# A change to a kernel

A Trainium2 kernel in raw Bass. Each change is traced through the code before it is run; then its result is given, and at the end why.

## The inputs

From the reference program:

~~~python
D_MODEL = 2048
BATCH = 1
SEQ = 256
DEPTH = 1
GLA_HEADS = 4
GLA_DK = D_MODEL // 2
GLA_DV = D_MODEL
GLA_HK = GLA_DK // GLA_HEADS
GLA_HV = GLA_DV // GLA_HEADS
GLA_RANK = 16
GLA_TAU = 16.0
GLA_CHUNK = 64
FOX_HEADS = 16
FOX_HD = D_MODEL // FOX_HEADS
FOX_BLOCK = 128
FOX_W = FOX_HEADS * FOX_HD
D_FF = 4 * D_MODEL
N_MOD = 6
EPS = 1e-6
IN_SIZES = (GLA_DK, GLA_DK, GLA_DV, GLA_DV, GLA_RANK,
            FOX_W, FOX_W, FOX_W, FOX_HEADS,
            D_MODEL, D_MODEL)
D_IN = 2 * GLA_DK + 2 * GLA_DV + GLA_RANK + 3 * FOX_W + FOX_HEADS + 2 * D_MODEL
kernel_name = "hybrid_gla_fox_adaln_block"
_drawn_inputs = setup_inputs
def setup_inputs(seed: int = 0) -> dict:
    key = jax.random.key(seed)
    ks = jax.random.split(key, 20)
    f32 = jnp.float32
    nrm = lambda k, shape, s: jax.random.normal(k, shape, f32) * s
    D = D_MODEL
    return {
        "x": nrm(ks[0], (BATCH, SEQ, D), 1.0),
        "c": nrm(ks[1], (BATCH, D), 1.0),
        "w_ada": nrm(ks[2], (DEPTH, D, N_MOD * D), 0.5 * D ** -0.5),
        "b_ada": nrm(ks[3], (DEPTH, N_MOD * D), 0.01),
        "g_norm1": 1.0 + nrm(ks[4], (DEPTH, D), 0.05),
        "w_in": nrm(ks[5], (DEPTH, D, D_IN), D ** -0.5),
        "w_gla_a_up": nrm(ks[6], (DEPTH, GLA_RANK, GLA_DK), GLA_RANK ** -0.5),
        "b_gla_a": 1.0 + nrm(ks[7], (DEPTH, GLA_DK), 0.5),
        "g_gla_out": 1.0 + nrm(ks[8], (DEPTH, GLA_HV), 0.05),
        "b_fox_f": 2.0 + nrm(ks[9], (DEPTH, FOX_HEADS), 1.0),
        "w_proj_gla": nrm(ks[10], (DEPTH, GLA_DV, D), GLA_DV ** -0.5),
        "w_proj_fox": nrm(ks[11], (DEPTH, FOX_W, D), FOX_W ** -0.5),
        "w_out": nrm(ks[12], (DEPTH, D, D), D ** -0.5),
        "g_norm2": 1.0 + nrm(ks[13], (DEPTH, D), 0.05),
        "w_ff1": nrm(ks[14], (DEPTH, D, D_FF), D ** -0.5),
        "w_ff2": nrm(ks[15], (DEPTH, D_FF, D), D_FF ** -0.5),
        "g_final": 1.0 + nrm(ks[16], (D,), 0.05),
    }
def setup_inputs(seed=0):
    import zlib
    import numpy as np
    out = dict(_drawn_inputs(seed))
    spreads = {}
    factors = {'b_ada': 3.465, 'g_norm1': 4.654, 'g_gla_out': 8.0, 'g_norm2': 8.0}
    for name, (base, spread) in spreads.items():
        noise = np.random.default_rng([zlib.crc32(name.encode()), seed]).standard_normal(out[name].shape)
        drawn = base * np.exp(spread * noise) if base else spread * noise
        out[name] = __import__('jax').numpy.asarray(drawn.astype(out[name].dtype))
    for name, factor in factors.items():
        out[name] = (out[name] * factor).astype(out[name].dtype)
    return out
~~~

## The kernel

This version passes the check below. Parts that the changes do not touch are left out, as marked.

~~~python
import concourse.bass as bass
from concourse import mybir
F32 = mybir.dt.float32
F32R = mybir.dt.float32r
ACT = mybir.ActivationFunctionType
ALU = mybir.AluOpType
AX_X = mybir.AxisListType.X
P = 128
D = 2048
S = 256
TT = S // P
KT = D // P
NB = 512
KU = 2
UG = KT // KU
LEAD = 3
RING = 4
# ... lines 18 to 20 left out
CH = 64
NC = S // CH
RANK = 16
TAU = 16.0
FH, FD = 16, 128
FSC = FD ** -0.5
GSC = HK ** -0.5
C_GQ, C_GK, C_GV, C_GG, C_LOW = 0, 1024, 2048, 4096, 6144
C_FQ, C_FK, C_FV, C_FL, C_GA, C_GB = 6160, 8208, 10256, 12304, 12320, 14368
# ... lines 30 to 34 left out
ADA0 = 8
def lay_out_phases():
    g, u, e, w, a, b = 1, ADA0 * UG + 1, 0, 0, ADA0, 0
    for ph in (FOX, GLA, MIX, OUT, FF):
        ph.update(g0=g, u0=u, e0=e, w0=w, a0=a, b0=b, nu=ph["n"] + len(ph["ada"]), na=len(ph["ada"]) // UG)
# ... lines 40 to 49 left out
        ph.update(pos_g=pos_g, pos_a=pos_a)
# ... lines 51 to 57 left out
def build(nc, x, c, w_ada, b_ada, g_norm1, w_in, w_gla_a_up, b_gla_a, g_gla_out, b_fox_f,
# ... lines 59 to 72 left out
    raw = [new(f"raw{i}", [P, KU, NB]) for i in range(RING)]
    whi = [new(f"whi{i}", [P, KU, NB], F32R) for i in range(RING)]
    wlo = [new(f"wlo{i}", [P, KU, NB], F32R) for i in range(RING)]
    hT = new("hT", [P, KT, 2, S], F32R)
# ... lines 77 to 79 left out
    x_in = at("x_in", [P, TT, D], r1)
    xT = at("xT", [P, KT, S], r1)
    ncrow = at("ncrow", [1, FH, S], r1)
    xn = at("xn", [P, TT, D], r1 + 16384)
# ... lines 84 to 127 left out
    ident = new("ident", [P, P])
    ones = new("ones", [P, P])
# ... lines 130 to 132 left out
    acc = new("acc", [P, 2, NB])
    bi = new("bi", [P, NB])
    gout = new("gout", [P, HV])
    modc = new("modc", [P, 4, KT])
    gcol = new("gcol", [P, 2, KT])
    cond = new("cond", [P, KT])
    vrow = at("vrow", [2 * KT, P], gs)
# ... lines 140 to 146 left out
    ps = [nc.alloc_psum_tensor(f"ps{i}", [P, 512], F32) for i in range(8)]
# ... lines 148 to 154 left out
    s_bi = nc.alloc_semaphore("s_bi")
# ... lines 156 to 159 left out
    s_small = nc.alloc_semaphore("s_small")
# ... lines 161 to 164 left out
    s_vt = nc.alloc_semaphore("s_vt")
    s_gcol = nc.alloc_semaphore("s_gcol")
    s_ce = nc.alloc_semaphore("s_ce")
    s_cd = nc.alloc_semaphore("s_cd")
    s_cond = nc.alloc_semaphore("s_cond")
    s_nss = nc.alloc_semaphore("s_nss")
    s_nms = nc.alloc_semaphore("s_nms")
    s_ny = nc.alloc_semaphore("s_ny")
    s_nr = nc.alloc_semaphore("s_nr")
    s_xna = nc.alloc_semaphore("s_xna")
# ... lines 175 to 180 stand in the diff
    s_hl = nc.alloc_semaphore("s_hl")
    s_hi = nc.alloc_semaphore("s_hi")
    s_lo = nc.alloc_semaphore("s_lo")
    s_pe = nc.alloc_semaphore("s_pe")
    s_ada = nc.alloc_semaphore("s_ada")
    s_modmm = nc.alloc_semaphore("s_modmm")
    s_mod = nc.alloc_semaphore("s_mod")
# ... lines 188 to 239 left out
    s_raw = [nc.alloc_semaphore(f"s_raw{i}") for i in range(RING)]
    w_ada_v = w_ada[0].rearrange("(p k) n -> p k n", k=KT)
    w_in_v = w_in[0].rearrange("(k p) n -> p k n", p=P)
# ... lines 243 to 253 left out
    def g_no(ph, it, g):
        return it * ph["n"] + (ph["g0"] + g)
    def u_slot(ph, pos):
        return (ph["u0"] + pos) % RING
    def landed(ph, it, pos):
        return it * (16 * ph["nu"] // RING) + 16 * ((ph["u0"] + pos) // RING + 1)
    def events(ph, it, e=0):
        return it * ph["ev"] + (ph["e0"] + e)
    def turned(ph, it, w=0):
        return it * ph["tr"] + (ph["w0"] + w)
    def bank_done(eng, ph, it, g, b, j, banks):
        if j == banks - 1:
            eng.wait_ge(s_pe, g_no(ph, it, g) + 1)
        else:
            eng.wait_ge(s_bank, it * ph["bk"] + (ph["b0"] + b + j + 1))
    def ada_no(ph, it, a=0):
        return it * ph["na"] + (ph["a0"] + a)
    with nc.Block() as block:
# ... lines 272 to 279 stand in the diff
                if mm == 0:
                    if isinstance(ag, int) and ag == 0:
                        pass
                    else:
                        sp.wait_ge(s_ada, ag * (2 * UG) - (2 * UG - 2))
# ... lines 285 to 306 stand in the diff
                    src[ph["pos_g"][g]] = ("g", g)
                for k, pos in enumerate(ph["pos_a"]):
                    src[pos] = ("a", k)
# ... lines 310 to 325 stand in the diff
                        load_ada(ada_no(ph, it, k // UG), freed, us, k % UG, ada_col[k // UG])
                    else:
                        load(*source(k, us, freed), freed, us)
            def phase(ph, make):
                if ph["its"] == 1:
                    body(ph, 0, *make(0))
# ... lines 332 to 334 left out
                with sp.Fori(1 if ph is FOX else 0, ph["its"]) as it:
                    body(ph, it, *make(it))
            def snap(v):
                return v if isinstance(v, int) else sp.snap(v)
            def fox(it):
                cols = [snap(it * NB + cc) for cc in (C_FQ, C_FK, C_FV)]
                return (lambda g, us, _: (raw[us][:], w_in_v[:, KU * (g % UG):KU * (g % UG) + KU,
                                                    bass.ds(cols[g // UG], NB)]),
                        [snap(it * NB + 3 * D)])
            def gla(it):
                qk = [snap(it * HK + C_GQ), snap(it * HK + C_GK)]
                cols = [None, snap(it * NB + C_GG), snap(it * NB + C_GV)]
# ... lines 347 to 353 left out
            def mix(it):
                n0 = snap(it * NB)
                cols = [snap(it * NB + C_GB), n0, snap(it * NB + C_GA), n0]
# ... lines 357 to 363 left out
            def ff(it):
                cols = [snap(it * D + NB * n) for n in range(4)]
                rows = [snap(it * KT + KU * n) for n in range(UG)]
                def source(g, us, freed):
                    r = raw[us]
                    if g < 4 * UG:
                        return r[:], wf1_v[:, KU * (g % UG):KU * (g % UG) + KU, bass.ds(cols[g // UG], NB)]
                    n = g // UG - 4
                    return r[:], wf2_v[:, bass.ds(rows[g % UG], KU), NB * n:NB * n + NB]
# ... lines 373 to 375 left out
            phase(MIX, mix)
            phase(OUT, wout)
            phase(FF, ff)
            for t in range(TT):
                sp.wait_ge(s_yo, t + 1)
                sp.dma_start(out_v[:, t, :], y_out[:, t, :]).then_inc(s_out, 16)
# ... lines 382 to 387 stand in the diff
            nc.gpsimd.memset(neghalf[:], -0.5)
            nc.gpsimd.memset(mhi[:], BIG)
            nc.gpsimd.memset(mlo[:], -BIG)
            nc.gpsimd.memset(tri[:], 1.0)
            nc.gpsimd.memset(tri16[:], 1.0 / TAU)
            nc.gpsimd.memset(fm[:], 0.0)
# ... lines 394 to 396 left out
            nc.gpsimd.affine_select(out=ident[:], in_=ident[:], compare_op=ALU.not_equal, fill=1.0, base=0,
# ... lines 398 to 402 left out
                nc.gpsimd.affine_select(out=fm[:, b * P:b * P + P], in_=fm[:, b * P:b * P + P],
                                        compare_op=ALU.is_ge, fill=-1e30, base=0,
                                        pattern=[[-1, P]], channel_multiplier=1).then_inc(s_mask, 1)
            pool.wait_ge(s_mask, 6)
            nc.gpsimd.memset(tri16[0:CH, CH:P], 0.0).then_inc(s_mask, 1)
            def norm_pow(r):
# ... lines 409 to 417 stand in the diff
                pool.wait_ge(s_gms, h + 1)
                nc.gpsimd.tensor_tensor(nst[:, 2, :], nst[:, 1, :], neghalf[:], ALU.pow).then_inc(s_gy, 1)
            norm_pow(1)
            norm_pow(2)
        @block.scalar
        def _(act):
            act.dma_start(cond[:], c[0].rearrange("(p k) -> p k", k=KT)).then_inc(s_c, 16)
            act.dma_start(vrow[0:KT, :], g_norm1[0].rearrange("(k n) -> k n", n=P)).then_inc(s_vrow, 16)
            act.dma_start(vrow[KT:2 * KT, :], g_norm2[0].rearrange("(k n) -> k n", n=P)).then_inc(s_vrow, 16)
            act.dma_start(x_in[:], x_v).then_inc(s_x, 16)
            act.dma_start(gout[:], g_gla_out[0].partition_broadcast(P)).then_inc(s_gout, 16)
            act.dma_start(wup[0:RANK, :, :], w_gla_a_up[0].rearrange("r (a n) -> r a n", n=NB)).then_inc(s_wup, 16)
            act.dma_start(wup[RANK:RANK + 1, :, :], b_gla_a[0:1].rearrange("r (a n) -> r a n", n=NB)).then_inc(s_wup, 16)
            act.dma_start(bf[32:32 + FH, :], b_fox_f[0].rearrange("(h a) -> h a", a=1)).then_inc(s_bf, 16)
            act.wait_ge(s_c, 16)
            nc.scalar.activation(ctmp[:], cond[:], ACT.Exp, scale=-1.0).then_inc(s_ce, 1)
            def norm_squares(r, src):
                for t in range(TT):
                    nc.scalar.activation(xn[:, t, :], src[:, t, :], ACT.Square,
                                         accum_out=nst[:, 0, t:t + 1]).then_inc(s_nss, 1)
            def norm_rows(r, src):
                act.wait_ge(s_nr, 4 * r + 4)
                nc.scalar.activation(xn[:, 1, :], src[:, 1, :], ACT.Copy,
                                     scale=nst[:, 5, 1:2]).then_inc(s_xna, 1)
            def norm_evac(r):
                act.wait_ge(s_xna, r + 1)
                for n in range(8):
                    t, b = n // 4, n % 4
                    act.wait_ge(s_xt, 8 * r + n + 1)
# ... lines 447 to 452 stand in the diff
                    nc.scalar.activation(dst[:, k, 0, :], xT[:, k, :], ACT.Copy).then_inc(s_hh, 1)
            def prep(ph, it, g):
                pos = ph["pos_g"][g]
                us, gs_ = u_slot(ph, pos), g_slot(ph, g)
                act.wait_ge(s_raw[us], landed(ph, it, pos))
                act.wait_ge(s_pe, g_no(ph, it, g) - (RING - 1))
                nc.scalar.activation(whi[gs_][:], raw[us][:], ACT.Copy).then_inc(s_hi, 1)
            def turn(ph, it, g, e, b, scale=1.0, banks=(0, 1, 2, 3)):
                for j, bank in enumerate(banks):
                    bank_done(act, ph, it, g, b, j, len(banks))
                    need = events(ph, it, e) if j == 0 else events(ph, it, e + j - 1)
                    if not (isinstance(need, int) and need <= 0):
                        act.wait_ge(s_evac, need)
                    nc.scalar.activation(tmp[:, j % 2, :], ps[bank][:, S:2 * S], ACT.Copy,
# ... lines 467 to 478 left out
            def fox_turned(n, j):
# ... lines 480 to 482 left out
                nc.scalar.activation(pT[:], ps[5][:, 0:3 * P], ACT.Copy).then_inc(s_ptc, 1)
# ... lines 484 to 489 left out
            def gla_attn(h):
# ... lines 491 to 495 left out
                for p0, p1, c0, c1 in ((0, CH, 0, 3 * P), (CH, P, CH, 2 * P), (CH, P, 2 * P + CH, 3 * P)):
                    nc.scalar.activation(amf[p0:p1, c0:c1], a3[p0:p1, c0:c1], ACT.Copy).then_inc(s_at, 1)
            def gla_squares(h):
                act.wait_ge(s_go, h + 1)
                if not (isinstance(h, int) and h == 0):
# ... lines 501 to 504 left out
            def take(ph, it, g, b, banks, dst, func, used, each):
                if not isinstance(it, int):
# ... lines 507 to 510 left out
            def gate_sigmoid(it, e):
                act.wait_ge(s_evac, events(MIX, it, e))
                nc.scalar.activation(gz[:], gz[:], ACT.Sigmoid).then_inc(s_gz, 1)
            def run(ph, it, steps, last=None):
                for g in range(ph["n"]):
                    if g + LEAD < (last or ph["n"] + LEAD):
# ... lines 517 to 531 stand in the diff
            def small_turn():
                act.wait_ge(s_pe, 1)
                nc.scalar.activation(tsm[:], ps[4][0:CH, S:2 * S], ACT.Copy).then_inc(s_sma, 1)
            def small_log():
                f = slice(32, 32 + FH)
                act.wait_ge(s_fz, 1)
# ... lines 538 to 552 left out
            def decay_evac():
                for b in range(4):
                    act.wait_ge(s_bt, b + 1)
                    nc.scalar.activation(bT[:, 2 * b:2 * b + 2, :],
                                         ps[4 + b][:].rearrange("p (a n) -> p a n", a=2),
                                         ACT.Copy).then_inc(s_btd, 1)
# ... lines 559 to 597 left out
            act.wait_ge(s_pe, g_no(MIX, 4, 0))
            for b in range(4):
                act.wait_ge(s_m, 12 * (b + 1))
                nc.scalar.activation(hT[:, 4 * b:4 * b + 4, 0, :], mT[:, 4 * b:4 * b + 4, :],
                                     ACT.Copy).then_inc(s_cvh, 1)
# ... lines 603 to 611 left out
            def ff_up(it, n):
                turn(FF, it, UG * n + UG - 1, 4 * n, 3 * n)
                for j in range(4):
                    a_no = it * 16 + (4 * n + j)
                    act.wait_ge(s_act, a_no + 1)
                    nc.scalar.activation(oaT[:, 4 * n + j, 0, :], t5[:, j % 2, S:2 * S], ACT.Copy).then_inc(s_acth, 1)
            def ff_steps(it):
                return {UG * n + UG - 1: [lambda n=n: ff_up(it, n)] for n in range(4)}
            with act.Fori(0, 3) as it:
                run(FF, it, ff_steps(it))
            run(FF, 3, ff_steps(3), last=FF["n"])
# ... lines 623 to 625 left out
        def _(dve):
            V = nc.vector
            dve.wait_ge(s_ce, 1)
            V.tensor_scalar(ctm2[:], ctmp[:], 1.0, None, ALU.add).then_inc(s_cd, 1)
            dve.wait_ge(s_cd, 1)
            V.reciprocal(ctmp[:], ctm2[:]).then_inc(s_cd, 1)
# ... lines 632 to 638 stand in the diff
                if mm == 0:
                    dve.wait_ge(s_bi, ag * 16 + 16)
                    if not (isinstance(ag, int) and ag == 0):
                        dve.wait_ge(s_modmm, ag)
                else:
                    dve.wait_ge(s_ada, ag * (2 * UG) + 2 * mm)
                for h in range(2):
                    k = 2 * mm + h
                    if k == 1:
                        i = V.tensor_scalar(acc[:, h, :], raw[us][:, h, :], cond[:, k:k + 1], None, ALU.mult)
                    else:
                        i = V.scalar_tensor_tensor(acc[:, h, :], raw[us][:, h, :], cond[:, k:k + 1],
                                                   bi[:] if k == 0 else acc[:, h, :], ALU.mult, ALU.add)
                    i.then_inc(s_ada, 1)
            def mod_cols(ag, col):
                dve.wait_ge(s_modmm, ag + 1)
                flat = modc[:].rearrange("p a k -> p (a k)")
                V.tensor_scalar(flat[:, bass.ds(col, 4)], ps[7][:, 0:4], 1.0, None, ALU.mult).then_inc(s_mod, 1)
            def mod_row(ag, dst, col):
                dve.wait_ge(s_modmm, ag + 1)
                V.tensor_scalar(dst[:, bass.ds(col, NB)], ps[7][:], 1.0, None, ALU.mult).then_inc(s_mod, 1)
            def norm_mean(count, s_in, out_sem, n):
                dve.wait_ge(s_in, count)
                V.tensor_scalar(nst[:, 1, :], nst[:, 0, :], 1.0 / n, EPS, ALU.mult, ALU.add).then_inc(out_sem, 1)
            def newton(s_seed, count, s_own, before):
                y, t1, t2, r_ = (nst[:, n, :] for n in (2, 3, 4, 5))
                dve.wait_ge(s_seed, count)
                V.tensor_tensor(t1, y, y, ALU.mult).then_inc(s_own, 1)
                dve.wait_ge(s_own, before + 1)
                V.tensor_tensor(t2, t1, nst[:, 1, :], ALU.mult).then_inc(s_own, 1)
                dve.wait_ge(s_own, before + 2)
                V.tensor_scalar(t1, t2, -0.5, 1.5, ALU.mult, ALU.add).then_inc(s_own, 1)
                dve.wait_ge(s_own, before + 3)
                V.tensor_tensor(r_, y, t1, ALU.mult).then_inc(s_own, 1)
                dve.wait_ge(s_own, before + 4)
            def norm_rows(r, src):
                newton(s_ny, r + 1, s_nr, 4 * r)
                V.tensor_scalar(xn[:, 0, :], src[:, 0, :], nst[:, 5, 0:1], None, ALU.mult).then_inc(s_xnd, 1)
# ... lines 677 to 683 stand in the diff
                        V.tensor_scalar(xT[:, k, :], xT[:, k, :], gcol[:, r, k:k + 1],
                                        modc[:, 2 * r, k:k + 1], ALU.mult, ALU.add).then_inc(s_ap, 1)
                    if k > 0:
                        dve.wait_ge(s_hh, KT * r + k)
                        V.tensor_tensor(dst[:, k - 1, 1, :], xT[:, k - 1, :],
                                        dst[:, k - 1, 0, :].bitcast(F32), ALU.subtract).then_inc(s_hl, 1)
            def lo(count, us, gs_):
                dve.wait_ge(s_hi, count)
                V.tensor_tensor(wlo[gs_][:], raw[us][:], whi[gs_][:].bitcast(F32),
# ... lines 693 to 714 stand in the diff
                ada_at = {s_: k for k, s_ in enumerate(ph["ada"])}
                for g in range(ph["n"]):
                    if g + LEAD < (last or ph["n"] + LEAD):
                        prep(ph, it, g + LEAD)
                    for step in steps.get(g, ()):
                        step()
                    if g in ada_at:
                        k = ada_at[g]
                        pos = ph["pos_a"][k]
                        ada(ada_no(ph, it, k // UG), k % UG, u_slot(ph, pos), landed(ph, it, pos))
            def join(ph, it, e, w, dst, scale=1.0, banks=(0, 1, 2, 3)):
                for j, bank in enumerate(banks):
                    dve.wait_ge(s_tmp, turned(ph, it, w + j) + 1)
                    if scale == 1.0:
                        i = V.tensor_tensor(dst(j), ps[bank][:, 0:S], tmp[:, j % 2, :], ALU.add)
# ... lines 730 to 734 left out
            def small_join():
                dve.wait_ge(s_sma, 1)
                V.tensor_tensor(sm[:], ps[4][0:CH, 0:S], tsm[:], ALU.add).then_inc(s_smd, 1)
                dve.wait_ge(s_smd, 1)
                dve.wait_ge(s_init, 2)
                V.tensor_copy(gl[0:RANK, :], sm[0:RANK, :]).then_inc(s_gl, 1)
                dve.wait_ge(s_bf, 16)
                V.tensor_scalar(sm[f, :], sm[f, :], bf[f, 0:1], None, ALU.add).then_inc(s_fz, 1)
# ... lines 743 to 748 left out
            def log_sigmoids():
                dve.wait_ge(s_fa, 3)
                dve.wait_ge(s_fz, 2)
                V.tensor_tensor(zm[f, :], zm[f, :], ab[f, :], ALU.subtract).then_inc(s_lf, 1)
                dve.wait_ge(s_aza, 6)
                dve.wait_ge(s_azd, 4)
                V.tensor_tensor(la[:], lm[:], la[:], ALU.subtract).then_inc(s_la, 1)
            def forget_cols():
                dve.wait_ge(s_ft, 1)
                V.tensor_copy(lft[:], ps[7][:, 0:TT * FH].rearrange("p (t h) -> p t h", t=TT)).then_inc(s_lft, 1)
            def forget_cums():
# ... lines 760 to 762 left out
                V.tensor_scalar(nct[:], ps[6][0:FH, 0:S], -1.0, None, ALU.mult).then_inc(s_fcd, 1)
            halves = (slice(0, P), slice(P, 3 * P))
            def fox_scores(n, j):
                dve.wait_ge(s_qk, n + 1)
                for b, sl in enumerate(halves):
                    V.scalar_tensor_tensor(fs[:, j % 2, sl], ps[4][:, sl], cumc[:, b, bass.ds(n, 1)],
                                           fm[:, sl], ALU.add, ALU.add).then_inc(s_S, 1)
# ... lines 770 to 776 left out
            def fox_out(n, j):
                dve.wait_ge(s_pv, n + 1)
                o = ps[6][:, 0:S]
                V.tensor_scalar(obT[:, bass.ds(n, 1), 0, :], o, 1.0, None, ALU.mult).then_inc(s_ob, 1)
                dve.wait_ge(s_ob, n * 2 + 1)
                V.tensor_tensor(obT[:, bass.ds(n, 1), 1, :], o,
                                obT[:, bass.ds(n, 1), 0, :].bitcast(F32), ALU.subtract).then_inc(s_ob, 1)
# ... lines 784 to 791 left out
            def gla_decays(h):
                bh = bT[:, bass.ds(h * 2, 2), :]
                V.tensor_scalar(qd[:], bh, 1.0, None, ALU.mult).then_inc(s_bh, 1)
                dve.wait_ge(s_bh, h * 2 + 1)
                q4 = qd[:].rearrange("p a (c t) -> p (a c) t", t=CH)
                V.tensor_tensor(kd[:].rearrange("p a (c t) -> p (a c) t", t=CH),
                                q4[:, :, CH - 1:CH].broadcast_to([P, 2 * NC, CH]), q4,
                                ALU.subtract).then_inc(s_bh, 1)
            def gla_decayed(h):
                dve.wait_ge(s_e, h * 3 + 3)
                V.tensor_tensor(qd[:], gq[:], ep[:], ALU.mult).then_inc(s_qd, 1)
                V.tensor_tensor(ki[:], gk[:], ki[:], ALU.mult).then_inc(s_qd, 1)
                V.tensor_tensor(kd[:], gk[:], kd[:], ALU.mult).then_inc(s_qd, 1)
                dve.wait_ge(s_qd, h * 5 + 1)
                last = ep[:].rearrange("p a (c t) -> p a c t", t=CH)[:, :, :, CH - 1:CH]
# ... lines 807 to 811 left out
                V.tensor_tensor(qv2[:], qv1[:, :, 1, :], last[:, :, 1, :].broadcast_to([P, 2, CH]),
                                ALU.mult).then_inc(s_qd, 1)
# ... lines 814 to 819 left out
            def gla_out(h):
# ... lines 821 to 823 left out
                for t in range(TT):
                    V.scalar_tensor_tensor(ot[:, t, :], ps[5 + t][:], nst[:, 5, t:t + 1], gout[:],
                                           ALU.mult, ALU.mult).then_inc(s_ot, 1)
                for t in range(TT):
                    dve.wait_ge(s_ot, h * 4 + (t + 1))
                    V.tensor_tensor(ot[:, t, :], ot[:, t, :], gg[:, t, :], ALU.mult).then_inc(s_ot, 1)
                dve.wait_ge(s_ot, h * 4 + 4)
            def gla_split(h, t):
# ... lines 832 to 834 left out
                V.tensor_scalar(hi, o, 1.0, None, ALU.mult).then_inc(s_oa, 1)
                dve.wait_ge(s_oa, h * 4 + (2 * t + 1))
                V.tensor_tensor(oaT[:, bass.ds(h * 4, 4), 1, t * P:t * P + P], o, hi.bitcast(F32),
                                ALU.subtract).then_inc(s_oa, 1)
# ... lines 839 to 856 left out
            def gated(it, e, x_, add):
                done = (lambda j: it * 12 + (4 + 2 * j if add else j))
                for j in range(4):
                    dve.wait_ge(s_tmp, turned(MIX, it, e + j) + 1)
                    V.tensor_tensor(mt[:, j % 2, :], ps[j][:, 0:S], tmp[:, j % 2, :], ALU.add).then_inc(s_evac, 1)
                    dve.wait_ge(s_evac, events(MIX, it, e + j) + 1)
                    dve.wait_ge(s_gz, x_ + 1)
                    row = mT[:, bass.ds(it * 4 + j, 1), :]
                    if not add:
                        V.tensor_tensor(row, mt[:, j % 2, :], gz[:, j, :], ALU.mult).then_inc(s_m, 1)
                    else:
                        V.tensor_tensor(mt[:, j % 2, :], mt[:, j % 2, :], gz[:, j, :], ALU.mult).then_inc(s_m, 1)
                        dve.wait_ge(s_m, done(j) + 1)
                        V.tensor_tensor(row, row, mt[:, j % 2, :], ALU.add).then_inc(s_m, 1)
# ... lines 871 to 887 left out
            for b in range(4):
                dve.wait_ge(s_cvh, b + 1)
                V.tensor_tensor(hT[:, 4 * b:4 * b + 4, 1, :], mT[:, 4 * b:4 * b + 4, :],
                                hT[:, 4 * b:4 * b + 4, 0, :].bitcast(F32), ALU.subtract).then_inc(s_cvl, 1)
            def residual(ph, it, g, e, b, n, gate, land):
                cols = slice(NB * n, NB * n + NB)
                for t in range(TT):
                    bank_done(dve, ph, it, g, b, t, TT)
                    V.tensor_tensor(t5[:, t, :], ps[2 * (n % 2) + t][:], gate[:, cols], ALU.mult).then_inc(s_evac, 1)
                if land:
                    dve.wait_ge(s_xl, 16)
                for t in range(TT):
                    dve.wait_ge(s_evac, events(ph, it, e + t) + 1)
                    V.tensor_tensor(xl[:, t, cols], xl[:, t, cols], t5[:, t, :], ALU.add).then_inc(s_x2, 1)
# ... lines 902 to 906 left out
            def ff_up(it, n):
                def lo_of(j):
                    a_no = it * 16 + (4 * n + j)
                    dve.wait_ge(s_acth, a_no + 1)
                    V.tensor_tensor(oaT[:, 4 * n + j, 1, :], t5[:, j % 2, S:2 * S],
                                    oaT[:, 4 * n + j, 0, :].bitcast(F32), ALU.subtract).then_inc(s_actl, 1)
                for j in range(4):
# ... lines 914 to 917 left out
                    V.scalar_tensor_tensor(t5[:, j % 2, S:2 * S], t5[:, j % 2, 0:S], 0.0, t5[:, j % 2, 0:S],
                                           ALU.max, ALU.mult).then_inc(s_act, 1)
# ... lines 920 to 927 left out
            with dve.Fori(0, 3) as it:
                run(FF, it, ff_steps(it))
            run(FF, 3, ff_steps(3), last=FF["n"])
            norm_mean(6, s_nss, s_nms, D)
            newton(s_ny, 3, s_nr, 8)
            dve.wait_ge(s_gfin, 16)
            for t in range(TT):
                V.scalar_tensor_tensor(y_out[:, t, :], xl[:, t, :], nst[:, 5, t:t + 1], gfin[:],
                                       ALU.mult, ALU.mult).then_inc(s_yo, 1)
        @block.tensor
        def _(pe):
# ... lines 939 to 948 stand in the diff
                                     start=(h == 0), stop=(h == 1))
                i.then_inc(s_modmm, 1)
            def mod_row(ag):
                pe.wait_ge(s_ada, ag * (2 * UG) + 2 * UG)
                pe.wait_ge(s_mod, ag)
# ... lines 954 to 969 stand in the diff
                    if not (isinstance(need, int) and need <= 0):
                        pe.wait_ge(s_evac, need)
                return wait
            def turned_unit(ph, it, g, e, src, ready, deltas=(-3, -2, -1, 0)):
                g_ = g % UG
                sl = g_slot(ph, g)
                pe.wait_ge(s_lo, g_no(ph, it, g) + 1)
                free = banks_free(ph, it, e, deltas)
                first, final = g_ == 0, g_ == UG - 1
                order = [(j, k) for j in range(4) for k in range(KU)]
                if not first and not final:
                    order = [(j, k) for k in range(KU) for j in range(4)]
                for j, k in order:
                    kt = KU * g_ + k
                    if first and k == 0:
# ... lines 985 to 988 left out
                    T.matmul(ps[j][:], whi[sl][:, k, w], src[:, kt, :, :], start=(kt == 0), stop=False,
                             skip_group_check=True)
# ... lines 991 to 995 left out
            def head_unit(it, g, e, deltas):
                g_, b0 = g % 4, 2 * (g // 4)
                sl = g_slot(GLA, g)
                pe.wait_ge(s_lo, g_no(GLA, it, g) + 1)
                free = banks_free(GLA, it, e, deltas)
                for j in range(2):
                    if g_ == 0:
                        free(j)
                    for k in range(4):
                        kt = 4 * g_ + k
# ... lines 1006 to 1013 left out
            def token_unit(ph, it, g, e, src, bank, ready, deltas=(-3, -2)):
                g_ = g % UG
                sl = g_slot(ph, g)
                pe.wait_ge(s_lo, g_no(ph, it, g) + 1)
                free = banks_free(ph, it, e, deltas)
                first, final = g_ == 0, g_ == UG - 1
                order = [(t, k) for t in range(TT) for k in range(KU)]
                for t, k in order:
                    kt = KU * g_ + k
                    if first and k == 0:
                        free(t)
                    if ready:
                        ready(kt)
                    tok = slice(t * P, t * P + P)
                    for n, (hl, w) in enumerate(((0, whi), (0, wlo), (1, whi))):
                        i = T.matmul(ps[bank + t][:], src[:, kt, hl, tok], w[sl][:, k, :],
                                     start=(kt == 0 and n == 0), stop=(kt == KT - 1 and n == 2))
                    if final and k == KU - 1 and (t, k) != order[-1]:
                        i.then_inc(s_bank, 1)
                i.then_inc(s_pe, 1)
# ... lines 1034 to 1045 stand in the diff
            for k in range(KT):
                pe.wait_ge(s_hl, k + 1)
                T.matmul(ps[4][0:CH, :], sh[:, k, :], hT[:, k, :, :], start=(k == 0), stop=False,
                         skip_group_check=True)
                i = T.matmul(ps[4][0:CH, 0:S], sl_[:, k, :], hT[:, k, 0, :], start=False, stop=(k == KT - 1),
                             skip_group_check=True)
            i.then_inc(s_pe, 1)
            def decay_logits():
# ... lines 1054 to 1056 left out
                pe.wait_ge(s_mod, ADA0)
                for n in range(4):
                    t, a = n // 2, n % 2
                    T.matmul(ps[4 + n][:], gl[:, t * P:t * P + P], wup[:, a, :], start=True,
# ... lines 1061 to 1069 left out
            def forget_sums():
# ... lines 1071 to 1077 left out
                T.matmul(ps[6][0:FH, P:S], lft[:, 1, :], tri[:], start=False, stop=True).then_inc(s_fc, 1)
# ... lines 1079 to 1107 left out
            def fox_pv(n, j):
# ... lines 1109 to 1114 left out
                T.matmul(ps[6][:, P:S], fv[:, 1, v], pT[:, 2 * P:3 * P], start=False, stop=True).then_inc(s_pv, 1)
# ... lines 1116 to 1152 left out
            def gla_values(h):
# ... lines 1154 to 1156 left out
                T.matmul(ps[6][:], am[:, 2, :], gv[:, 1, :], start=False, stop=True).then_inc(s_go, 1)
# ... lines 1158 to 1194 left out
            def mix(it, steps):
                def unit(g):
                    n = g // UG
                    if g == UG:
                        pe.wait_ge(s_ob, 2 * FH)
                    if g == 3 * UG:
                        pe.wait_ge(s_oa, 4 * 4)
                    turned_unit(MIX, it, g, 4 * n, (hT, obT, hT, oaT)[n], None)
                run(MIX, it, merge(steps, {13: [lambda: mod_row(ada_no(MIX, it))],
                                           27: [lambda: mod_row(ada_no(MIX, it, 1))]}), unit)
            fox(0, {2: [decay_logits], 4: [forget_turn], 5: [forget_sums], 6: [decay_sums]})
            with pe.Fori(1, 4) as it:
                fox(it, fox_steps(it - 1))
            gla(0, fox_steps(3))
            with pe.Fori(1, 4) as it:
                gla(it, gla_steps(it - 1))
            mix(0, gla_steps(3))
            with pe.Fori(1, 4) as it:
                mix(it, {})
# ... lines 1214 to 1220 stand in the diff
                    if n < 4:
                        ready = None
                        if n == 0:
                            ready = (lambda kt: pe.wait_ge(s_hl, KT + kt + 1))
                        turned_unit(FF, it, g, 4 * n, obT, ready)
                    else:
                        ready = None
                        if n == 4:
                            ready = (lambda kt: pe.wait_ge(s_actl, it * 16 + (kt + 1)))
                        token_unit(FF, it, g, 8 + 2 * n, oaT, 2 * (n % 2), ready)
                run(FF, it, {}, unit)
            with pe.Fori(0, 4) as it:
# ... lines 1233 to 1249 left out
~~~

## The check

Each version is built for the chip and then run in the instruction-level simulator with its race detector on. The run must end, and the outputs must be finite and agree with the reference within bounds. A version can fail by a data race, a semaphore race, a deadlock, NaN or inf, wrong values, a read of memory that it has not written, or a refusal by the build. The simulator fills memory that was never written with NaN and refuses most reads of bytes that still belong to an earlier tile.

## Change 1, to the kernel above

~~~diff
--- before.py
+++ after.py
@@ -175,6 +175,8 @@
     s_xnd = nc.alloc_semaphore("s_xnd")
     s_xt = nc.alloc_semaphore("s_xt")
     s_xte = nc.alloc_semaphore("s_xte")
+    s_adp = nc.alloc_semaphore("s_adp")
+    s_act_on = nc.alloc_semaphore("s_act_on")
     s_acol = nc.alloc_semaphore("s_acol")
     s_ap = nc.alloc_semaphore("s_ap")
     s_hh = nc.alloc_semaphore("s_hh")
@@ -272,8 +274,8 @@
         @block.sync
         def _(sp):
             def load(dst, src, freed, uslot):
-                if freed:
-                    sp.wait_ge(*freed)
+                for sem, count in freed:
+                    sp.wait_ge(sem, count)
                     sp.sem_inc(s_go_on, 1)
                 sp.dma_start(dst, src).then_inc(s_raw[uslot], 16)
             def load_ada(ag, freed, uslot, mm, col):
@@ -285,22 +287,28 @@
                         sp.sem_inc(s_go_on, 1)
                     sp.dma_start(bi[0:1, :], b_ada[0:1, bass.ds(col, NB)]).then_inc(s_bi, 16)
                 load(raw[uslot][:], w_ada_v[:, KU * mm:KU * mm + KU, bass.ds(col, NB)], freed, uslot)
+            small = raw[0][:].rearrange("p k n -> p (k n)").rearrange("p (k n) -> p k n", k=KT)
+            sp.wait_ge(s_small, 1)
+            sp.dma_start(small[:, :, 0:RANK], w_in_v[:, :, C_LOW:C_LOW + RANK]).then_inc(s_small, 16)
+            sp.dma_start(small[:, :, 32:32 + FH], w_in_v[:, :, C_FL:C_FL + FH]).then_inc(s_raw[0], 16)
+            def first_ada(i, par, mm):
+                a = i * (2 * UG) + (UG * par + mm - RING)
+                if not (isinstance(i, int) and a < 0):
+                    freed = [(s_ada, a * 2 + 2), (s_adp, a + 1)]
+                elif a == -1:
+                    freed = [(s_lo, 1)]
+                else:
+                    freed = []
+                return freed
+            def first_pair(i):
+                cols = [sp.snap(i * NB + D), sp.snap(i * NB)] if not isinstance(i, int) else [D, 0]
+                for par in range(2):
+                    for mm in range(UG):
+                        load_ada(i * 2 + par, first_ada(i, par, mm), (1 + mm) % RING, mm, cols[par])
             sp.wait_ge(s_init, 1)
-            for n in range(2):
-                for mm in range(UG):
-                    u = UG * n + mm
-                    load_ada(n, (s_ada, 2 * (u - RING + 1)) if u >= RING else None, u % RING, mm, n * NB)
-            with sp.Fori(2, ADA0) as n:
-                col = sp.snap(n * NB)
-                for mm in range(UG):
-                    load_ada(n, (s_ada, n * (2 * UG) + 2 * (mm - RING + 1)), mm % RING, mm, col)
-            u = ADA0 * UG
-            small = raw[u % RING][:].rearrange("p k n -> p (k n)").rearrange("p (k n) -> p k n", k=KT)
-            sp.wait_ge(s_small, 1)
-            sp.dma_start(small[:, :, 0:RANK], w_in_v[:, :, C_LOW:C_LOW + RANK],
-                         ).then_inc(s_small, 16)
-            sp.dma_start(small[:, :, 32:32 + FH], w_in_v[:, :, C_FL:C_FL + FH],
-                         ).then_inc(s_raw[u % RING], 16)
+            first_pair(0)
+            with sp.Fori(1, ADA0 // 2) as i:
+                first_pair(i)
             def body(ph, it, source, ada_col):
                 src = {}
                 for g in range(ph["n"]):
@@ -310,16 +318,16 @@
                 for k in range(1, RING + 1):
                     src[-k] = ("g", -k)
                 if ph is FOX and isinstance(it, int):
-                    for k in range(2, RING + 1):
-                        src[-k] = ("first", ADA0 * UG + 1 - k)
+                    for k in range(1, RING + 1):
+                        src[-k] = ("first", ADA0 * UG - k)
                 for pos in range(ph["nu"]):
                     kind, k = src[pos - RING]
                     if kind == "g":
-                        freed = (s_lo, g_no(ph, it, k) + 1)
+                        freed = [(s_lo, g_no(ph, it, k) + 1)]
                     elif kind == "a":
-                        freed = (s_ada, ada_no(ph, it, k // UG) * (2 * UG) + 2 * (k % UG + 1))
+                        freed = [(s_ada, ada_no(ph, it, k // UG) * (2 * UG) + 2 * (k % UG + 1))]
                     else:
-                        freed = (s_ada, 2 * (k + 1))
+                        freed = [(s_ada, 2 * (k + 1)), (s_adp, k + 1)]
                     kind, k = src[pos]
                     us = u_slot(ph, pos)
                     if kind == "a":
@@ -382,6 +390,7 @@
             sp.wait_ge(s_out, 16 * TT)
         @block.gpsimd
         def _(pool):
+            nc.gpsimd.memset(raw[0][:], 0.0).then_inc(s_small, 1)
             nc.gpsimd.memset(bi[:], 0.0).then_inc(s_init, 1)
             nc.gpsimd.memset(ident[:], 0.0)
             nc.gpsimd.memset(ones[:], 1.0).then_inc(s_ones, 1)
@@ -409,9 +418,6 @@
                 pool.wait_ge(s_nms, r + 1)
                 nc.gpsimd.tensor_tensor(nst[:, 2, :], nst[:, 1, :], neghalf[:], ALU.pow).then_inc(s_ny, 1)
             norm_pow(0)
-            u = ADA0 * UG
-            pool.wait_ge(s_ada, 2 * (u - RING + 1))
-            nc.gpsimd.memset(raw[u % RING][:], 0.0).then_inc(s_small, 1)
             pool.wait_ge(s_fcd, 2)
             nc.gpsimd.dma_start(ncrow[0:1, :, :], nct[:]).then_inc(s_rowcum, 16)
             with pool.Fori(0, 4) as h:
@@ -447,6 +453,16 @@
                     nc.scalar.activation(xT[:, 4 * b:4 * b + 4, t * P:t * P + P],
                                          ps[b][:].rearrange("p (k n) -> p k n", k=4),
                                          ACT.Copy).then_inc(s_xte, 1)
+            def norm1_split(i):
+                for k in range(4):
+                    kt = i * 4 + k
+                    act.wait_ge(s_ap, kt + 1)
+                    if isinstance(i, int):
+                        nc.scalar.activation(hT[:, kt, 0, :], xT[:, kt, :], ACT.Copy).then_inc(s_hh, 1)
+                    else:
+                        act.sem_inc(s_act_on, 1)
+                        nc.scalar.activation(hT[:, bass.ds(kt, 1), 0, :], xT[:, bass.ds(kt, 1), :],
+                                             ACT.Copy).then_inc(s_hh, 1)
             def norm_split(r, dst):
                 for k in range(KT):
                     act.wait_ge(s_ap, KT * r + k + 1)
@@ -517,15 +533,16 @@
                         prep(ph, it, g + LEAD)
                     for step in steps.get(g, ()):
                         step()
+            act.wait_ge(s_raw[0], 16)
+            act.wait_ge(s_small, 17)
+            nc.scalar.activation(whi[0][:], raw[0][:], ACT.Copy).then_inc(s_hi, 1)
             act.wait_ge(s_x, 16)
             norm_squares(0, x_in)
             norm_rows(0, x_in)
             norm_evac(0)
-            u = ADA0 * UG
-            act.wait_ge(s_raw[u % RING], 16 * (u // RING + 1))
-            act.wait_ge(s_small, 17)
-            nc.scalar.activation(whi[0][:], raw[u % RING][:], ACT.Copy).then_inc(s_hi, 1)
-            norm_split(0, hT)
+            with act.Fori(1, ADA0 // 2) as i:
+                norm1_split(i - 1)
+            norm1_split(ADA0 // 2 - 1)
             for g in range(LEAD):
                 act.wait_ge(s_raw[u_slot(FOX, g)], landed(FOX, 0, g))
                 nc.scalar.activation(whi[g_slot(FOX, g)][:], raw[u_slot(FOX, g)][:], ACT.Copy).then_inc(s_hi, 1)
@@ -632,7 +649,7 @@
             dve.wait_ge(s_cd, 2)
             V.tensor_tensor(cond[:], cond[:], ctmp[:], ALU.mult).then_inc(s_cond, 1)
             dve.wait_ge(s_vt, 1)
-            V.tensor_copy(gcol[:], ps[7][:, 0:2 * KT].rearrange("p (a k) -> p a k", a=2)).then_inc(s_gcol, 1)
+            V.tensor_copy(gcol[:], ps[3][:, 0:2 * KT].rearrange("p (a k) -> p a k", a=2)).then_inc(s_gcol, 1)
             dve.wait_ge(s_cond, 1)
             def ada(ag, mm, us, count):
                 dve.wait_ge(s_raw[us], count)
@@ -677,7 +694,7 @@
             def norm_split(r, dst):
                 V.scalar_tensor_tensor(gcol[:, r, :], modc[:, 2 * r + 1, :], 1.0, gcol[:, r, :],
                                        ALU.add, ALU.mult).then_inc(s_acol, 1)
-                dve.wait_ge(s_acol, r + 1)
+                dve.wait_ge(s_acol, 5)
                 dve.wait_ge(s_xte, 8 * r + 8)
                 for k in range(KT + 1):
                     if k < KT:
@@ -693,22 +710,73 @@
                                 ALU.subtract).then_inc(s_lo, 1)
             def prep(ph, it, g):
                 lo(g_no(ph, it, g) + 1, u_slot(ph, ph["pos_g"][g]), g_slot(ph, g))
-            for n in range(2):
-                for mm in range(UG):
-                    u = UG * n + mm
-                    ada(n, mm, u % RING, 16 * (u // RING + 1))
-                mod_cols(n, 4 * n)
-                if n == 0:
-                    norm_mean(2, s_nss, s_nms, D)
+            def ada_first(i, par, mm):
+                n = i * 2 + par
+                us = (1 + mm) % RING
+                dve.wait_ge(s_raw[us], i * (16 * 2 * UG // RING) + 16 * (2 * par + (1 + mm) // RING + 1))
+                if mm == 0:
+                    dve.wait_ge(s_bi, n * 16 + 16)
+                    if not isinstance(i, int):
+                        dve.wait_ge(s_modmm, n - 1)
                 else:
-                    norm_rows(0, x_in)
-            with dve.Fori(2, ADA0) as n:
-                for mm in range(UG):
-                    ada(n, mm, mm % RING, n * (16 * UG // RING) + 16 * (mm // RING + 1))
-                mod_cols(n, n * 4)
-            lo(1, ADA0 * UG % RING, 0)
-            dve.wait_ge(s_mod, ADA0)
-            norm_split(0, hT)
+                    dve.wait_ge(s_ada, n * (2 * UG) + 2 * mm)
+                V.scalar_tensor_tensor(acc[:, par, :], raw[us][:, 0, :], cond[:, 2 * mm:2 * mm + 1],
+                                       bi[:] if mm == 0 else acc[:, par, :], ALU.mult, ALU.add).then_inc(s_ada, 2)
+            def mod_first(i, par):
+                dve.wait_ge(s_modmm, i * 2 + (par + 1))
+                flat = modc[:].rearrange("p a k -> p (a k)")
+                V.tensor_scalar(flat[:, bass.ds(i * 4 + (0 if par else KT), 4)], ps[6 + par][:, 0:4],
+                                1.0, None, ALU.mult).then_inc(s_mod, 1)
+            def norm1_cols(i):
+                blk = bass.ds(i * 4, 4)
+                dve.wait_ge(s_mod, i * 2 + 2)
+                V.scalar_tensor_tensor(gcol[:, 0, blk], modc[:, 1, blk], 1.0, gcol[:, 0, blk],
+                                       ALU.add, ALU.mult).then_inc(s_acol, 1)
+                dve.wait_ge(s_acol, i + 1)
+            def norm1_apply(i, k):
+                kt = i * 4 + k
+                row = xT[:, bass.ds(kt, 1), :]
+                V.tensor_scalar(row, row, gcol[:, 0, bass.ds(kt, 1)], modc[:, 0, bass.ds(kt, 1)],
+                                ALU.mult, ALU.add).then_inc(s_ap, 1)
+            def norm1_lo(i, k):
+                kt = i * 4 + k
+                dve.wait_ge(s_hh, kt + 1)
+                V.tensor_tensor(hT[:, bass.ds(kt, 1), 1, :], xT[:, bass.ds(kt, 1), :],
+                                hT[:, bass.ds(kt, 1), 0, :].bitcast(F32), ALU.subtract).then_inc(s_hl, 1)
+            def first_pair(i):
+                for par in range(2):
+                    for mm in range(UG):
+                        ada_first(i, par, mm)
+                        if isinstance(i, int):
+                            if (par, mm) == (0, 6):
+                                norm_mean(2, s_nss, s_nms, D)
+                            if (par, mm) == (1, 0):
+                                norm_rows(0, x_in)
+                        elif par == 0:
+                            if mm == 2:
+                                mod_first(i - 1, 1)
+                                norm1_cols(i - 1)
+                            if mm == 3:
+                                dve.wait_ge(s_xte, 8)
+                            if 3 <= mm < 7:
+                                norm1_apply(i - 1, mm - 3)
+                            if mm > 3:
+                                norm1_lo(i - 1, mm - 4)
+                        if par == 1 and mm == 2:
+                            mod_first(i, 0)
+                        if isinstance(i, int) and (par, mm) == (0, 2):
+                            lo(1, 0, 0)
+            first_pair(0)
+            with dve.Fori(1, ADA0 // 2) as i:
+                first_pair(i)
+            last = ADA0 // 2 - 1
+            mod_first(last, 1)
+            norm1_cols(last)
+            for k in range(5):
+                if k < 4:
+                    norm1_apply(last, k)
+                if k > 0:
+                    norm1_lo(last, k - 1)
             for g in range(LEAD):
                 lo(g + 2, u_slot(FOX, g), g_slot(FOX, g))
             def run(ph, it, steps, last=None):
@@ -939,10 +1007,7 @@
             T = nc.tensor
             def mod_cols(ag):
                 pe.wait_ge(s_ada, ag * (2 * UG) + 2 * UG)
-                if isinstance(ag, int) and ag == 0:
-                    pe.wait_ge(s_gcol, 1)
-                else:
-                    pe.wait_ge(s_mod, ag)
+                pe.wait_ge(s_mod, ag)
                 for j in range(4):
                     for h in range(2):
                         i = T.matmul(ps[7][:, j:j + 1], acc[:, h, j * P:j * P + P], ones[:, 0:1],
@@ -954,16 +1019,31 @@
                 for h in range(2):
                     i = T.matmul(ps[7][:], ones[:], acc[:, h, :], start=(h == 0), stop=(h == 1))
                 i.then_inc(s_modmm, 1)
-            def norm_turn(r):
-                for n in range(8):
-                    t, b = n // 4, n % 4
-                    pe.wait_ge(s_xna if t else s_xnd, r + 1)
-                    if n >= 4:
-                        pe.wait_ge(s_xte, 8 * r + n - 3)
-                    for k in range(4):
-                        i = T.transpose(ps[b][:, k * P:k * P + P],
-                                        xn[:, t, (4 * b + k) * P:(4 * b + k + 1) * P], ident[:])
-                    i.then_inc(s_xt, 1)
+            def norm_turn(r, n):
+                t, b = n // 4, n % 4
+                pe.wait_ge(s_xna if t else s_xnd, r + 1)
+                if n >= 4:
+                    pe.wait_ge(s_xte, 8 * r + n - 3)
+                for k in range(4):
+                    i = T.transpose(ps[b][:, k * P:k * P + P],
+                                    xn[:, t, (4 * b + k) * P:(4 * b + k + 1) * P], ident[:])
+                i.then_inc(s_xt, 1)
+            def ada_first(i, par, mm):
+                us = (1 + mm) % RING
+                pe.wait_ge(s_raw[us], i * (16 * 2 * UG // RING) + 16 * (2 * par + (1 + mm) // RING + 1))
+                if mm == 0 and not isinstance(i, int):
+                    pe.wait_ge(s_mod, i * 2 + (par - 1))
+                for j in range(4):
+                    m = T.matmul(ps[6 + par][:, j:j + 1], raw[us][:, 1, j * P:j * P + P],
+                                 cond[:, 2 * mm + 1:2 * mm + 2], start=(mm == 0 and j == 0), stop=False,
+                                 skip_group_check=True)
+                m.then_inc(s_adp, 1)
+            def sum_first(i, par):
+                pe.wait_ge(s_ada, i * (4 * UG) + 2 * UG * (par + 1))
+                for j in range(4):
+                    m = T.matmul(ps[6 + par][:, j:j + 1], acc[:, par, j * P:j * P + P], ones[:, 0:1],
+                                 start=False, stop=(j == 3), skip_group_check=True)
+                m.then_inc(s_modmm, 1)
             def banks_free(ph, it, e, deltas):
                 def wait(j):
                     need = events(ph, it, e) + deltas[j]
@@ -1034,12 +1114,23 @@
             pe.wait_ge(s_vrow, 32)
             pe.wait_ge(s_ident, 1)
             pe.wait_ge(s_ones, 1)
-            T.transpose(ps[7][:, 0:2 * KT], vrow[:], ident[0:2 * KT, 0:2 * KT]).then_inc(s_vt, 1)
-            mod_cols(0)
-            mod_cols(1)
-            norm_turn(0)
-            with pe.Fori(2, ADA0) as n:
-                mod_cols(n)
+            T.transpose(ps[3][:, 0:2 * KT], vrow[:], ident[0:2 * KT, 0:2 * KT]).then_inc(s_vt, 1)
+            pe.wait_ge(s_cond, 1)
+            for par in range(2):
+                for mm in range(UG):
+                    ada_first(0, par, mm)
+                    if par == 1 and mm >= 2:
+                        if mm == 2:
+                            pe.wait_ge(s_gcol, 1)
+                        norm_turn(0, mm - 2)
+                sum_first(0, par)
+            norm_turn(0, 6)
+            norm_turn(0, 7)
+            with pe.Fori(1, ADA0 // 2) as i:
+                for par in range(2):
+                    for mm in range(UG):
+                        ada_first(i, par, mm)
+                    sum_first(i, par)
             pe.wait_ge(s_lo, 1)
             sh, sl_ = (w[0][:].rearrange("p k n -> p (k n)").rearrange("p (k n) -> p k n", k=KT)
                        for w in (whi, wlo))
@@ -1214,7 +1305,8 @@
             run(OUT, 0, {}, lambda g: token_unit(
                 OUT, 0, g, 2 * (g // UG), hT, 2 * (g // UG % 2),
                 (lambda kt: pe.wait_ge(s_cvl, kt // 4 + 1)) if g < UG else None))
-            norm_turn(1)
+            for n in range(8):
+                norm_turn(1, n)
             def ff(it):
                 def unit(g):
                     n = g // UG
~~~

### Trace

1. Inventory, in the diff's order.
 - Semaphores: `s_adp` and `s_act_on` are added.
 - SP `load`: `freed` becomes a list of (semaphore, count).
 - SP start: the small weights move from raw unit 64 to unit 0 (`raw[0]`), and the 64 ada units become ring indices 1..64. The order is pairs: par 0 at column `i*NB + D`, par 1 at `i*NB`.
 - SP `body`: the four predecessors of FOX become first units 60..63.
 - Pool: the memset of `raw[0]` moves to the start.
 - ACT: `norm1_split` is added, and the small split moves first.
 - DVE: `gcol` is read from `ps[3]`. The even k row goes to `acc[:, par, :]`, and `s_ada` rises by 2. Norm1 is interleaved in the loop.
 - PE: the odd k row goes by matmul to `ps[6+par]`, `sum_first` adds `acc`, and `norm_turn` takes n.

2. Ring arithmetic. Unit u = 16i + 8par + mm uses slot (1+mm)%4. Its count is 64i + 16(2par + (1+mm)//4 + 1), which equals 16((1+u)//4+1).
 - u=0: slot 1, count 16. u=3: slot 0, count 32, the small load having given the first 16. u=16: slot 1, count 80 = 16(17//4+1). u=63: slot 0, count 272.
 - FOX has u0 = 65, so pos 0 is slot 1 with count 16(65//4+1) = 272. Slot 1 was filled by indices 1, 5, ..., 61, which is 16 loads or 256, so 272 is the next one. The counts agree.

3. Can a load overwrite a slot still being read? Unit u replaces a = u-4, and its waits are `(s_ada, a*2 + 2), (s_adp, a + 1)`.
 - DVE gives 2 per unit, and PE gives 1 on the last of four matmuls, which finish in order.
 - u=4 waits for 2 and 1; u=16 for 26 and 13; u=63 for 120 and 60.
 - u=3 replaces the small weights and waits for `s_lo` 1. `lo(1, 0, 0)` waits for `s_hi` 1, so ACT's read is finished too.
 - FOX pos 0..3 wait for units 60..63, by `2 * (k + 1)` and `k + 1`. Both readers are covered, and no slot semaphore has two loads in flight.

4. Small weights. Pool zeroes `raw[0]` and raises `s_small` to 1, SP waits for it, and the two DMAs write disjoint columns. ACT waits for `s_raw[0]` 16 and `s_small` 17, the full sum 1+16. `whi[0]` and `wlo[0]` stay until the small matmuls. The next writer, prep of FOX g=3 in slot 0, waits for `s_pe` 5-4+1-1 = 1.

5. That last figure needs care: `g_no` is 1+3 = 4, less RING-1 = 3, which gives 1. This is the small group's own increment, so the slot is safe.

6. Is `bi` safe? SP's bias load for ag waits for `s_ada` 16ag-14, the first unit of ag-1, the only reader in that group. DVE waits for `s_bi` 16n+16. For ag=1 the count is 2, which matches the increment of 2.

7. `acc[:, par, :]`. Inside a group DVE waits for `s_ada` 16n+2mm, which covers its own read after write. At mm=0, i≥1, it waits for `s_modmm` n-1: n=2 needs 1 (`sum_first(0,0)`), n=3 needs 2, n=7 needs 6. Each is the last reader of the same half. `sum_first` waits for 32i+16(par+1): 16, 32, ..., 128. The FOX ada group, ag=8, waits for `s_modmm` 8 before it writes either half.

8. PSUM accumulation. Only mm=0, j=0 has start, which clears the bits of the whole bank in all four quadrants (128 outputs). Columns 1..3 then overwrite at their first matmul and add later, and `sum_first` adds. The Trainium skill's PSUM page states exactly this rule. The interleaved transposes of `norm_turn` write banks 0..3, while the open group is in bank 7, so its bits are untouched.

9. Reuse of banks 6 and 7. PE at (i, par, 0) waits for `s_mod` 2i+par-1: (1,0) needs 1, `mod_first(0,0)`; (1,1) needs 2, `mod_first(0,1)`; (3,1) needs 6. DVE reads one bank while PE fills the other. `decay_logits` waits for `s_mod` 8 before banks 4..7.

10. Was the `gcol` order lost when `mod_cols` lost `wait_ge(s_gcol, 1)`? Bank 3 is rewritten only by `norm_turn(0, 3)`, after PE's `s_gcol` wait at par 1, mm 2. DVE's own read of `gcol` in `norm1_cols(0)` follows `s_modmm` 2, which PE raises after that same wait. The chain closes the DVE-to-DVE hazard.

11. Values. Odd rows are `raw[us][:, 1, ...]` with `cond[:, 2*mm+1]`, even rows `raw[us][:, 0, :]` with `cond[:, 2*mm]`, bias once through `bi`, and ones sums the partitions. Par 0 is the scale and lands in columns 16+4i; par 1 is the shift, in 4i. `norm1_cols` uses `modc[:, 1, blk]` as scale and `norm1_apply` uses `modc[:, 0, ...]` as shift. PE reads `cond` after `s_cond` 1.

12. Norm1 in the loop. Trip i handles block i-1: columns at mm 2, apply k=0..3 at mm 3..6, lo k=0..3 at mm 4..7. Block 3 comes after the loop. `s_acol` runs 1..4, so the constant 5 in `norm_split(1)` is right. `s_ap`, `s_hh` and `s_hl` end at 16, as KT*r expects. ACT runs blocks 0..2 in its loop, then block 3. `xT` is applied only after `s_xte` 8; lo waits for `s_hh`, which follows `s_ap`.

13. Can the engines block each other?
 - DVE mm=2 waits for `s_hi` 1, which needs only the small DMAs. Unit 3 is loaded after that.
 - PE at (0,1,2) waits for `s_xnd`, which DVE gives after unit 8. Unit 8's load needs unit 4 done by both.
 - PE turns 4 and 5 wait for `s_xna` and for `s_xte` 1 and 2; ACT needs only `s_nr` 4 and turns 0 and 1.
 - DVE trip 1 mm=3 waits for `s_xte` 8; PE makes turns 6 and 7 after `sum_first(0,1)`, whose `s_ada` 32 is already given.
 - Trip 3: PE (3,1,0) needs `s_mod` 6, from DVE (3,0,2), which needs `s_modmm` 6 from trip 2.
 No cycle appears.

14. Aliasing. `xT` shares bytes with `x_in`. The first evacuation waits for `s_xna` (row 1 read) and `s_xt` 1, behind `s_xnd` (row 0 read). `hT` is written earlier than before but is its own allocation.

15. Legality. `then_inc(s_ada, 2)` sits on a VectorE instruction. The Trainium skill's overview says compute semaphores increment by 1, and the other printed engine increments are 1. Whether the builder refuses 2 is not shown; counts are consistent if it accepts. The fp32 matmul with a one-column moving operand has the same shape as in `mod_cols`. Run-time [P,1] scalars already occur in `fox_scores`. Left-out source lines also receive `freed`, now a list; their use is not printed.

16. Weighing. Slots, counts, banks and lifetimes all close. The riskiest new access is PE's read of raw slots beside DVE's, closed by the `s_adp` entry in `first_ada` and `body`. What remains is a build refusal of the increment by 2, possible but unsupported by a printed check. The forecast is a pass.

Verdict before the run: it passes the check (chance of passing: 84 in 100).

### Result

The version passed the check.

## Why change 1 passed

A near version failed with a data race:

~~~text
PsumBankConflict: PSUM bank conflict (core 0): DVE READ(ps4) and the earlier PE WRITE(ps4) both use PSUM bank 4, partitions 0-31, and nothing orders them: the earlier instruction is PE instruction #46 and engine DVE is only synchronized with PE instructions through #37.
Prior Instruction I-7681 :  PE Matmult wait:S[s_raw3]>=48 out=[dt.float32@ps4_set+1:[[512, 128], [1, 1]]] in=[dt.float32@cond_118_set+5:[[16, 128], [1, 1]], dt.float32@raw3_52_set+512:[[1024, 128], [1, 128]]] start_tensor_calc=False stop_tensor_calc=False tile_size=(128, 128) tile_position=(0, 0) 
[cut]
~~~

From that version to this one (the hunks that bear on the fault; 2 others are left out):

~~~diff
--- before.py
+++ after.py
@@ -727,8 +726,6 @@
                 dve.wait_ge(s_modmm, i * 2 + (par + 1))
                 flat = modc[:].rearrange("p a k -> p (a k)")
-                for j in range(4):
-                    v = V.tensor_scalar(flat[:, bass.ds(i * 4 + (j + (0 if par else KT)), 1)],
-                                        ps[4 + j][:, par:par + 1], 1.0, None, ALU.mult)
-                v.then_inc(s_mod, 1)
+                V.tensor_scalar(flat[:, bass.ds(i * 4 + (0 if par else KT), 4)], ps[6 + par][:, 0:4],
+                                1.0, None, ALU.mult).then_inc(s_mod, 1)
             def norm1_cols(i):
                 blk = bass.ds(i * 4, 4)
@@ -1034,16 +1031,17 @@
             def ada_first(i, par, mm):
                 us = (1 + mm) % RING
-                pe.wait_ge(s_raw[us], i * (4 * 2 * UG * 2) + 16 * (2 * par + (1 + mm) // RING + 1))
+                pe.wait_ge(s_raw[us], i * (16 * 2 * UG // RING) + 16 * (2 * par + (1 + mm) // RING + 1))
                 if mm == 0 and not isinstance(i, int):
                     pe.wait_ge(s_mod, i * 2 + (par - 1))
                 for j in range(4):
-                    m = T.matmul(ps[4 + j][:, par:par + 1], raw[us][:, 1, j * P:j * P + P],
-                                 cond[:, 2 * mm + 1:2 * mm + 2], start=(mm == 0), stop=False)
+                    m = T.matmul(ps[6 + par][:, j:j + 1], raw[us][:, 1, j * P:j * P + P],
+                                 cond[:, 2 * mm + 1:2 * mm + 2], start=(mm == 0 and j == 0), stop=False,
+                                 skip_group_check=True)
                 m.then_inc(s_adp, 1)
             def sum_first(i, par):
                 pe.wait_ge(s_ada, i * (4 * UG) + 2 * UG * (par + 1))
                 for j in range(4):
-                    m = T.matmul(ps[4 + j][:, par:par + 1], acc[:, par, j * P:j * P + P], ones[:, 0:1],
-                                 start=False, stop=True)
+                    m = T.matmul(ps[6 + par][:, j:j + 1], acc[:, par, j * P:j * P + P], ones[:, 0:1],
+                                 start=False, stop=(j == 3), skip_group_check=True)
                 m.then_inc(s_modmm, 1)
             def banks_free(ph, it, e, deltas):
~~~

The place most likely to break is DVE's read of one finished ada group while PE already accumulates the next. Here each parity has its own bank. `mod_first` reads `ps[6 + par][:, 0:4]` after `s_modmm` reaches i*2+par+1, and PE refills that bank only after `pe.wait_ge(s_mod, i * 2 + (par - 1))`. PE on (0,1) fills bank 7 while DVE reads bank 6. On (1,0) it refills bank 6 after `s_mod` 1.

The near version spread both parities over banks 4 to 7, as columns `par:par + 1` of `ps[4 + j]`. Its message fits exactly: the write is `ps4_set+1`, which is par 1. `s_raw3>=48` gives mm 2, since 16*(2+0+1) = 48. DVE calls `mod_first(0, 0)` at that unit and reads column 0 of the same bank. Its `s_modmm` wait covers only `sum_first(0, 0)`, not the matmuls of par 1.

The deciding rule is in the message and in the Trainium skill's PSUM page: two engines on one bank and quadrant need an order even for disjoint columns. Packing four columns of a parity into one bank also needs `start=(mm == 0 and j == 0)`, because a start clears the bits of the whole bank.

The trace in hindsight. The forecast was right. Step 9 decided it, with step 8 for the start flag.

Step 10 is false in "Bank 3 is rewritten only by `norm_turn(0, 3)`": n = 7 gives b = 3 too, and later units write `ps[3]`. Turn 3 is merely the first rewriter, and it follows the `s_gcol` wait, so the conclusion stands.

Step 4's "5-4+1-1 = 1" is not the code's expression; step 5 gives the right one, 4-3 = 1. The slot 0 of FOX g=3 rests on `g_slot`, which is left out. The left-out `source` lines that take `freed` were likewise unseen.

The pass settles that the build and simulator accept the increment of 2 in step 15; a chip run is not run.

To carry over. When a change lets PE start the next PSUM group before another engine has read the previous one, check that the two groups lie in different banks, not just different columns. Then check that refilling the read bank waits for the reader.
